# A change to a kernel

A Trainium2 kernel in raw Bass. Each change is traced through the code before it is run; then its result is given, and at the end why.

## The inputs

From the reference program:

~~~python
D_MODEL = 2048
BATCH = 1
SEQ = 512
DEPTH = 1
DEC_BATCH = 8
DEC_SEQ = 1
PAST_LEN = 4096
PAGE_SIZE = 128
N_GROUPS = 4
G_WIDTH = D_MODEL // N_GROUPS
A_CONV = 3
RET_HEADS = 4
RET_DK = G_WIDTH // RET_HEADS
RET_DV = G_WIDTH // RET_HEADS
RET_CHUNK = 128
ROPE_BASE = 10000.0
RWKV_HEAD = 64
RWKV_HEADS = G_WIDTH // RWKV_HEAD
W_LORA = 64
A_LORA = 64
G_LORA = 128
SHIFT_W = 3 * G_WIDTH + W_LORA + A_LORA + G_LORA
RWKV_GN_EPS = 64e-5
D_CONV = 31
N_MEM = 256
XA_HEADS = 4
XA_HD = D_MODEL // XA_HEADS
D_FF = 4 * D_MODEL
A_COLS = 3 * G_WIDTH
B_COLS = 4 * G_WIDTH
C_COLS = SHIFT_W
D_COLS = 2 * G_WIDTH
P_IN = A_COLS + B_COLS + C_COLS + D_COLS
EPS = 1e-6
kernel_name = 'hybrid_parallel_groups_decoder_step'
~~~

The reference program's inputs, by name, type and shape:

~~~text
x_prompt: float32 [1, 512, 2048]
x_sample: float32 [8, 1, 2048]
mem_prompt: float32 [1, 256, 2048]
state_conv_a: float32 [1, 8, 2, 512]
state_ret: float32 [1, 8, 4, 128, 128]
state_shift: float32 [1, 8, 1792]
state_wkv: float32 [1, 8, 8, 64, 64]
state_conv_d: float32 [1, 8, 30, 512]
cache_mem_k: float32 [1, 8, 256, 4, 512]
cache_mem_v: float32 [1, 8, 256, 4, 512]
g_mix: float32 [1, 2048]
w_in: float32 [1, 2048, 6400]
conv_a_w: float32 [1, 3, 512]
mu_c: float32 [1, 1792]
w0: float32 [1, 512]
w2: float32 [1, 64, 512]
a0: float32 [1, 512]
a2: float32 [1, 64, 512]
g2: float32 [1, 128, 512]
k_k: float32 [1, 512]
k_a: float32 [1, 512]
r_k: float32 [1, 512]
lnx_g: float32 [1, 512]
lnx_b: float32 [1, 512]
conv_d_w: float32 [1, 31, 512]
conv_d_b: float32 [1, 512]
ln_d_g: float32 [1, 512]
ln_d_b: float32 [1, 512]
w_out: float32 [1, 2048, 2048]
g_xa: float32 [1, 2048]
g_mem: float32 [1, 2048]
wq_x: float32 [1, 2048, 2048]
wk_x: float32 [1, 2048, 2048]
wv_x: float32 [1, 2048, 2048]
wo_x: float32 [1, 2048, 2048]
g_mlp: float32 [1, 2048]
w_up: float32 [1, 2048, 8192]
w_down: float32 [1, 8192, 2048]
g_final: float32 [2048]
~~~

## The kernel

This version passes the check below. Parts that the changes do not touch are left out, as marked.

~~~python
from contextlib import ExitStack
import numpy as np
import concourse.bass as bass
from concourse import mybir
F32 = mybir.dt.float32
F32R = mybir.dt.float32r
ACT = mybir.ActivationFunctionType
ALU = mybir.AluOpType
AX = mybir.AxisListType.X
P = 128
DM = 2048
KT = DM // P
# ... lines 13 to 15 left out
H2 = T // 2
# ... lines 17 to 31 left out
FB = 8
# ... lines 33 to 40 left out
UPG = FB * QT
DQ = KT // 4
GROUPS = UPG + FB * DQ
# ... lines 44 to 104 left out
CST = {}
# ... lines 106 to 113 left out
OFF_ACC = OFF_RSTD + T
OFF_SQ = OFF_ACC + T
OFF_STG = OFF_SQ + 2 * T
OFF_MISC = OFF_STG + 2 * T
OFF_Y = W_COLS - KT * T
# ... lines 119 to 123 left out
    def done(self, ins):
        self.n += 1
        ins.then_inc(self.sem, 1)
        self.eng.wait_ge(self.sem, self.base + self.n)
# ... lines 128 to 130 left out
def program(nc, A, O):
    ctx = ExitStack()
    with ctx:
        sems = {}
        def S(name):
            if name not in sems:
                sems[name] = ctx.enter_context(nc.semaphore(name))
            return sems[name]
        def at(kind, name):
            parts = ("x", "o", "m", "f") if kind in ("sq", "acc") else ("mem", "x", "y", "o", "a", "m")
            return parts.index(name) * (KT + (kind == "acc"))
# ... lines 142 to 149 left out
        ones, epst = (sb(n, [P, CST[n][1]]) for n in ("ones", "eps"))
# ... lines 151 to 173 left out
        sb("after", [P, 2 * FT * T - 2 * KT * NM])
        gp = ctx.enter_context(nc.psum_tensor("gp", [P, 2, 2, 512], F32))
        mp = ctx.enter_context(nc.psum_tensor("mp", [P, 4, 512], F32))
# ... lines 177 to 190 left out
        def pr(name, j):
            c = PRM[name][0] + j
            return prm[:, c:c + 1]
# ... lines 194 to 196 left out
        acc = wk(OFF_ACC, T)
        rstd = wk(OFF_RSTD, T)
        sq = wk(OFF_SQ, 2, T)
# ... lines 200 to 501 left out
        def b_dve(dve, h, step):
# ... lines 503 to 531 left out
            if step == 7:
# ... lines 533 to 536 left out
                for c in range(1, nrc):
                    mine(f"s{c - 1}")
                    V.scalar_tensor_tensor(out=b_s[:, c, :], in0=b_s[:, c - 1, :], scalar=gam[h] ** RC, in1=mp[:, 2, c * RC:(c + 1) * RC],
                                           op0=ALU.mult, op1=ALU.add).then_inc(updates, 1)
# ... lines 541 to 551 left out
            if step == 9:
                dve.wait_ge(products, ret(RET_PE, h, "mean"))
                mine("os")
                V.scalar_tensor_tensor(out=halves(b_o), in0=mp[:, 0:2, 0:H2], scalar=-1.0 / RC, in1=halves(b_o), op0=ALU.mult, op1=ALU.add).then_inc(updates, 1)
            if step == 10:
                dve.wait_ge(copies, ret(RET_ACT, h, "std"))
                V.reciprocal(b_t, b_t).then_inc(updates, 1)
# ... lines 559 to 579 left out
        def act_in(act, lane, u):
# ... lines 581 to 594 left out
            if u == 39:
                for j in range(GT):
                    act.wait_ge(S("norm_xc"), j + 1)
                    nc.scalar.activation(d_t[:, j, :], d_c[:, j, :], ACT.Square).then_inc(S("norm_sq"), 1)
# ... lines 599 to 743 left out
        def c_act(act, lane):
# ... lines 745 to 754 left out
            for n in range(2):
                act.wait_ge(S("c_turned"), n + 1)
                nc.scalar.activation(cs_T[:, 16 * n:16 * n + 16, :], w_banks[1][:, 2 * n:2 * n + 2, :].rearrange("p q (b j) -> p (q b) j", b=8),
                                     ACT.Copy).then_inc(S("c_t"), 1)
            def ahead(i):
# ... lines 760 to 763 left out
                nc.scalar.activation(g_iv, c_ld[:, :, ts], ACT.Exp, scale=-1.0).then_inc(S("wkv_gates"), 1)
            def main(i, z, step):
# ... lines 766 to 771 left out
                if step == 1:
                    act.wait_ge(products, nth(BY_PE, i, "bk"))
                    nc.scalar.activation(w_nat[z][:, 0:2, :, :], quarter(z, 0), ACT.Copy).then_inc(copies, 1)
                for l in range(1, LEVELS):
                    if step == 2 * l + 1:
                        act.wait_ge(products, nth(BY_PE, i, f"W{l}"))
                        nc.scalar.activation(w_W[z], quarter(z, 0, 0), ACT.Copy).then_inc(copies, 1)
                        if i == NCH - 1 and l < LEVELS - 1:
# ... lines 780 to 782 left out
                            for k in Y_ORDER[3 * l - 3:3 * l]:
                                nc.scalar.activation(xh[:, k, :], Y[:, k, :], ACT.Copy).then_inc(S("xh"), 1)
                if step == 12:
                    act.wait_ge(products, nth(BY_PE, i, "rhs"))
                    nc.scalar.activation(w_Y[z], quarter(z, 1, 0), ACT.Copy).then_inc(copies, 1)
                if step == 13:
                    act.wait_ge(products, nth(BY_PE, i, "sol"))
                    nc.scalar.activation(w_UD[z][:, 0, :, :], quarter(z, 0, 0), ACT.Copy, scale=-1.0).then_inc(copies, 1)
# ... lines 791 to 797 left out
            def square(j):
                act.wait_ge(S("norm_xc"), base("c", "xc") + j + 1)
                nc.scalar.activation(c_t[:, j, :], c_o[:, j, :], ACT.Square).then_inc(S("norm_sq"), 1)
            def root(j):
# ... lines 802 to 812 left out
        def c_pe(pe, early):
# ... lines 814 to 932 left out
            def var(j):
                pe.wait_ge(S("norm_sq"), base("c", "sq") + j + 1)
# ... lines 935 to 972 left out
        def c_dve(dve, lane):
# ... lines 974 to 1032 left out
            def main(i, z, step):
# ... lines 1034 to 1038 left out
                def both(m):
# ... lines 1040 to 1042 left out
                if step == 1:
                    dve.wait_ge(products, nth(BY_PE, i, "AB"))
                    V.tensor_tensor(AB, quarter(z, 2), both(m_lt[:, :]), ALU.mult).then_inc(updates, 1)
# ... lines 1046 to 1051 left out
                    V.tensor_tensor(RR, quarter(z, 3), both(m_le[:, :]), ALU.mult).then_inc(updates, 1)
# ... lines 1053 to 1069 left out
                if step == 13:
# ... lines 1071 to 1073 left out
                    V.tensor_tensor(x_dS, c_S, w_end[:, i % 4, :].unsqueeze(2).broadcast_to([P, GT, CH]), ALU.mult).then_inc(updates, 1)
                if step == 14:
# ... lines 1076 to 1079 left out
                    V.tensor_tensor(c_S, quarter(z, 2, 1), x_dS, ALU.add).then_inc(updates, 1)
            def with_bonus(i, z, step):
# ... lines 1082 to 1096 left out
                if step == 9 and i < GT:
                    dve.wait_ge(S("c_bonus"), 3 * i + 2)
                    V.tensor_scalar(Y[:, 8 + i, :], Y[:, 8 + i, :], pr("lnx_b", i), None, ALU.add).then_inc(S("c_bonus"), 1)
# ... lines 1100 to 1103 left out
            def center(j):
                dve.wait_ge(S("norm_mean"), base("c", "mean") + j + 1)
                V.scalar_tensor_tensor(out=halves(c_o[:, j, :]), in0=mp[:, 0:2, 0:H2], scalar=-1.0 / 64,
                                       in1=halves(c_o[:, j, :]), op0=ALU.mult, op1=ALU.add).then_inc(S("norm_xc"), 1)
            def scale(j):
# ... lines 1109 to 1111 left out
                V.scalar_tensor_tensor(out=c_o[:, j, :], in0=c_o[:, j, :], scalar=pr("lnx_g", j), in1=Y[:, 8 + j, :],
                                       op0=ALU.mult, op1=ALU.add).then_inc(S("c_sum"), 1)
# ... lines 1114 to 1127 left out
        def act_mix(act, lane):
            c_act(act, lane)
            for k in Y_ORDER[-GT:]:
                act.wait_ge(S("c_done"), k - 7)
                nc.scalar.activation(xh[:, k, :], Y[:, k, :], ACT.Copy).then_inc(S("xh"), 1)
# ... lines 1133 to 1136 left out
        HT = KT // 4
# ... lines 1138 to 1172 left out
        def act_exp(act, h):
            act.wait_ge(S("t_bias"), h + 1)
            for t in range(NT):
                nc.scalar.activation(p_r[:, t, :], mp[:, t // 2, (t % 2) * NM:(t % 2 + 1) * NM], ACT.Exp, scale=XA_SCALE,
                                     bias=p_m[:, 1, t:t + 1], accum_out=p_m[:, 2, t:t + 1]).then_inc(S("t_exp"), 1)
        def act_sample_exp(act, h):
            act.wait_ge(S("s_bias"), h + 1)
            nc.scalar.activation(s_r, mp[:, 3, 0:NM], ACT.Exp, scale=XA_SCALE, bias=s_m[:, 1:2],
# ... lines 1181 to 1269 left out
        def dve_back(dve, lane, h):
            dve.wait_ge(S("s_back"), h + 1)
            rows = mp[:, 2, :].rearrange("p (d j r) -> p d j r", d=HT, j=4)
            lane.done(nc.vector.tensor_copy(Y[:, h * HT:(h + 1) * HT, NP:NP + 4], rows[:, :, :, 0]))
            lane.tell(nc.vector.tensor_copy(Y[:, h * HT:(h + 1) * HT, NP + 4:NP + 8], rows[:, :, :, 1]), S("s_out"), h + 1)
        def dve_norm(dve, lane, h):
# ... lines 1276 to 1280 left out
            lane.done(V.reciprocal(p_m[:, 2, :], p_m[:, 2, :]))
            lane.tell(V.tensor_tensor(p_r, p_r, p_m[:, 2, :].unsqueeze(2).broadcast_to([P, NT, NM]), ALU.mult), S("t_norm"), h + 1)
# ... lines 1283 to 1289 left out
        def dve_sample_norm(dve, lane, h):
# ... lines 1291 to 1295 left out
            lane.done(V.reciprocal(s_m[:, 2:3], s_m[:, 2:3]))
# ... lines 1297 to 1334 left out
        D = wk(OFF_Y, KT * T).rearrange("p (d q m t n) -> p d q m t n", d=DQ, q=2, m=2, t=2)
        acc_f, rstd_f = wk(0, 2, H2), wk(T, 2, H2)
        sq_f = wk(2 * T, 2, 2, 2 * H2)
        sq_l = wk(6 * T, 2, 2, 2, H2)
        s_f = wk(10 * T, 2, T)
        u_landed = [S(f"u_landed{b}") for b in range(2)]
        u_first = [S(f"u_first{c}") for c in range(4)]
        landed_sem = raw_landed + [S("raw4_landed")]
# ... lines 1343 to 1348 stand in the diff
            if g < UPG:
                return len(EV_UP) * g + EV_UP.index(what) + 1
            return len(EV_UP) * UPG + len(EV_DOWN) * (g - UPG) + EV_DOWN.index(what) + 1
        def D_tile(k):
            return D[:, k // 4, k % 4 // 2, k % 2, :, :].rearrange("p t n -> p (t n)")
        def raw_of(r):
            return raw4[:, :] if r % DEEP == RING else raw[:, r % DEEP, :]
        def sums_of(n):
# ... lines 1357 to 1388 left out
        def _(sp):
# ... lines 1390 to 1418 left out
            for w in range(4 * KT):
# ... lines 1420 to 1423 left out
                if w == 8:
                    sp.wait_ge(S("xl"), KT + at("xl", "o"))
                    sp.wait_ge(S("ss"), 3)
# ... lines 1427 to 1443 left out
            for g in range(GROUPS):
                for a in (A11, A21, A22, A12):
# ... lines 1446 to 1462 left out
                    else:
                        f, dq = (g - UPG) // DQ, (g - UPG) % DQ
                        n = f * KT + 4 * dq + (a in (A21, A22))
# ... lines 1466 to 1470 left out
        def _(pool):
            pool.wait_ge(lo_ready, RING)
            for i in range(1, U_MLP // RING):
                if i == U_OUT // RING + 1:
                    pool.wait_ge(S("wkv_updates0"), nth(BY_DVE, NCH - 2, "S"))
                    pool.wait_ge(S("wkv_updates1"), nth(BY_DVE, NCH - 1, "S"))
                    for m, k in enumerate(Y_ORDER[:-GT]):
                        pool.wait_ge(S("xh"), at("xh", "y") + m + 1)
# ... lines 1479 to 1491 left out
            for dq in range(DQ):
                pool.wait_ge(S("u_stored0"), 32 * (UPG // 2))
                if dq:
                    pool.wait_ge(S("u_stored1"), 32 * (UPG // 2))
                nc.gpsimd.memset(D[:, dq, :, :, :, :], 0.0).then_inc(S("m_zero"), 1)
            for g in range(UPG, GROUPS - DQ):
                f, dq = (g - UPG) // DQ + 1, (g - UPG) % DQ
                pool.wait_ge(unit_done, U_MLP + SEVEN * g)
                for i in range(2 * dq, min(2 * dq + 2, SEVEN)):
                    u_load(f, i)
                if UPG < g <= UPG + DQ:
                    dq = g - UPG - 1
                    pool.wait_ge(m_evac, ev(UPG + dq, "d_fin"))
                    pool.wait_ge(S(f"x_spilled{dq}"), 32)
                    if dq:
# ... lines 1507 to 1512 stand in the diff
                pe.wait_ge(evac, t + 1)
                last_unit = len(units) - 1
                for q, (s, k0) in enumerate(units):
                    pe.wait_ge(lo_ready, u + (q + 1))
                    for kt in range(UK):
                        if ready is not None:
                            pe.wait_ge(ready, base + k0 + kt + 1)
# ... lines 1520 to 1538 left out
            def gemm_tile(name, n, t0, u0, moving=x_moving, cols=two, then=None, each=None):
                product(n + t0, n % 2, ((2 * (n % 2), 0), (2 * (n % 2) + 1, UK)), 2 * n + u0, moving, cols,
                        S("xl") if n == 0 else None, at("xl", name), then, each)
            def sum_squares(name, n, cols):
                pe.wait_ge(S("acc"), n + at("acc", name))
                for h, (c0, c1) in enumerate(cols):
                    last = nc.tensor.matmul(mp[:, h, 0:c1 - c0], ones[:, :], acc[:, c0:c1], start=True, stop=True)
# ... lines 1546 to 1567 left out
            def gram(k):
                for b in range(2):
                    rows = Mm[:, k, b * P:(b + 1) * P]
                    last = nc.tensor.matmul(mp[:, b, 0:P], rows, rows, start=(k == 0), stop=(k == KT - 1))
                if k == KT - 1:
                    last.then_inc(S("gram"), 1)
            def sum_diagonal(q):
                if q == 0:
                    pe.wait_ge(S("norm_consts"), 48)
                    pe.wait_ge(S("diagonal"), 1)
                    nc.tensor.matmul(mp[:, 0, 0:NM], ones[:, :], acc[:, 0:NM], start=True, stop=True).then_inc(S("ss"), 1)
            for n in range(2 * KT):
                gemm_tile("mem", n, 0, U_KV, m_moving, mem, then=sum_diagonal if n == 1 else None, each=gram if n == 0 else None)
                if n == KT + 4:
                    sum_squares("x", KT + 1, two).then_inc(S("ss"), 1)
# ... lines 1583 to 1590 left out
            def out_tile(n, i):
                k = Y_ORDER[i]
                q, kt = k // UK, k % UK
                pe.wait_ge(S("xl"), at("xl", "y") + i + 1)
# ... lines 1595 to 1612 left out
            for n in range(KT):
                gemm_tile("o", n, t0 + KT, U_Q, then=(lambda q, n=n: pe_attn(pe, 2 * (n - HT) + q)) if n >= HT else None)
                if n == 0:
                    sum_squares("o", KT + 1, two).then_inc(S("ss"), 1)
# ... lines 1617 to 1621 left out
            part(0, 0, 0, UK, at("xl", "a"))
            pe_probs(pe, 3)
            part(0, 1, 0, UK // 2, at("xl", "a"))
# ... lines 1625 to 1631 left out
            part(0, 1, UK // 2, UK, at("xl", "a")).then_inc(unit_done, 2)
# ... lines 1633 to 1643 left out
            def seven_up(g):
                z = g % 2
                for i, bank in enumerate((pa(z), pc_(z), pb(z), pd(z), pc_(z), pa(z), pd(z))):
                    pe.wait_ge(S("m_lo"), SEVEN * g + i + 1)
                    if g == 0:
                        pe.wait_ge(S("xl"), at("xl", "m") + i + 1)
# ... lines 1650 to 1653 left out
                    if i == 1 and g == 1:
                        pe.wait_ge(S("root"), 5)
                    if i == 1 and g >= 2:
                        pe.wait_ge(m_evac, ev(g - 2, "cross"))
                    if i == 2 and g >= 2:
                        pe.wait_ge(m_evac, ev(g - 2, "u2"))
                    if i == 4:
                        pe.wait_ge(m_evac, ev(g, "w"))
                    if i == 5:
                        pe.wait_ge(S("m_t"), g + 1)
                    if i == 6:
                        pe.wait_ge(m_evac, ev(g, "c22"))
                    chain(g, i, bank, 0, UK, xs_hi[i], xs_lo[i], i < 4).then_inc(unit_done, 1)
                    if g == 0 and i == 3:
                        pe.wait_ge(S("acc"), KT + 1 + at("acc", "m"))
                        for h, (c0, c1) in enumerate(two):
                            last = nc.tensor.matmul(mp[:, 2 + h, 0:H2], ones[:, :], acc[:, c0:c1], start=True, stop=True)
                        last.then_inc(S("ss"), 1)
            def seven_down(g):
                d = g - UPG
                f, dq = d // DQ, d % DQ
                for i, bank in enumerate((two_a, two_c, two_b, two_d, two_c, two_a, two_d)):
# ... lines 1676 to 1678 left out
                    elif dq == 0 and i == 0:
                        pe.wait_ge(u_landed[f % 2], 16 * SEVEN * ((f + 1) // 2))
                    if i == 0:
                        pe.wait_ge(S("m_a"), UPG)
                        if d:
                            pe.wait_ge(m_evac, ev(g - 1, "a_fin"))
                    if i == 1:
                        pe.wait_ge(m_evac, ev(g - 1, "c_fin" if d else "cross"))
                    if i == 2:
                        pe.wait_ge(m_evac, ev(g - 1, "u2"))
                    if i == 3 and d:
                        pe.wait_ge(m_evac, ev(g - 1, "d_fin"))
                    if i == 4:
                        pe.wait_ge(m_evac, ev(g, "w"))
                    if i == 5:
                        pe.wait_ge(S("m_t"), g + 1)
# ... lines 1695 to 1711 stand in the diff
            def split(i, ubase, s):
                act.wait_ge(raw_landed[s], i * 16 + 16 * (ubase // RING + 1))
                if not (isinstance(i, int) and ubase + RING * i < RING):
                    act.wait_ge(unit_done, i * RING + (ubase + s - (RING - 1)))
                nc.scalar.activation(hi[:, s, :], raw[:, s, :], ACT.Copy).then_inc(hi_ready, 1)
            def squares_and_hi(name, src, n, g, do_sq=True):
                for k in range(KT):
                    if k >= 2 and do_sq:
                        act.wait_ge(S("acc"), k + at("acc", name))
                    if do_sq:
                        nc.scalar.activation(sq[:, k % 2, 0:n], src(k), ACT.Square).then_inc(S("sq"), 1)
                    sc = pr(g, k) if g else 1.0
                    nc.scalar.activation(xh[:, k, 0:n], src(k), ACT.Copy, scale=sc).then_inc(S("xh"), 1)
            def root(k, n, mean, cols, to):
                act.wait_ge(S("ss"), k)
                for h, (c0, c1) in enumerate(cols):
                    ins = nc.scalar.activation(to[:, c0:c1], mp[:, h, 0:c1 - c0], ACT.Sqrt, scale=1.0 / mean, bias=epst[:, 0:1])
                    if h < len(cols) - 1:
                        lane.done(ins)
                lane.tell(ins, S("root"), k)
# ... lines 1732 to 1735 left out
            for n, t in (("eps", epst), ("ident", ident), ("ones", ones)):
# ... lines 1737 to 1739 left out
            nc.scalar.activation(sq[:, 0, 0:1], stg[:, 0, 0:1], ACT.Sqrt)
            act.wait_ge(S("prm_loaded"), 16)
            for k in range(KT):
                if k % 4 == 0:
                    act.wait_ge(S(f"mem_loaded{k // 4}"), 16)
                nc.scalar.activation(mh[:, k, :], Mm[:, k, :], ACT.Copy, scale=pr("g_mem", k)).then_inc(S("xh"), 1)
# ... lines 1746 to 1750 left out
            for n in range(2 * KT):
                split(n // 2, U_KV + RING, 2 * (n % 2))
                split(n // 2, U_KV + RING, 2 * (n % 2) + 1)
                if n == 0:
                    act.wait_ge(S("norm_consts"), 48)
                    root(1, NM, DM, ((0, NM),), rstd)
                if n == KT + 6:
                    root(2, T, DM, two, rstdx)
# ... lines 1759 to 1762 left out
                if n < KT:
# ... lines 1764 to 1767 left out
                    nc.scalar.activation(xh[:, n, :], X[:, n, :], ACT.Copy, scale=pr("g_mix", n)).then_inc(S("xh"), 1)
                    if n >= 2:
                        act.wait_ge(S("acc"), n + at("acc", "x"))
                    nc.scalar.activation(sq[:, n % 2, :], X[:, n, :], ACT.Square).then_inc(S("sq"), 1)
            turned_store(KT - 1)
            act.wait_ge(S("xl"), at("xl", "y"))
# ... lines 1774 to 1783 left out
            def hi_of_x(k, g):
                nc.scalar.activation(xh[:, k, :], X[:, k, :], ACT.Copy, scale=pr(g, k)).then_inc(S("xh"), 1)
            def residual(t0, u0, name, g, after):
                for n in range(KT):
# ... lines 1788 to 1795 left out
                    act.wait_ge(S("acc"), n + 1 + at("acc", name))
                    nc.scalar.activation(sq[:, n % 2, :], X[:, n, :], ACT.Square).then_inc(S("sq"), 1)
# ... lines 1798 to 1803 left out
            root(3, T, DM, two, rstd)
            def hi_of_y(h):
                act.wait_ge(S("t_out"), HT * (h + 1))
                act.wait_ge(S("s_out"), h + 1)
                for k in range(h * HT, (h + 1) * HT):
                    nc.scalar.activation(xh[:, k, :], Y[:, k, :], ACT.Copy).then_inc(S("xh"), 1)
# ... lines 1810 to 1821 left out
            def load_back(c):
                act.wait_ge(S("xl"), at("xl", "a") + 4 * c + 4)
# ... lines 1824 to 1827 left out
            def m_hi(n):
                g, i = n // SEVEN, n % SEVEN
                if n >= SEVEN * GROUPS:
# ... lines 1831 to 1836 left out
                nc.scalar.activation(hi_of(n), source(n), ACT.Copy).then_inc(hi_ready, 1)
            def x_hi(i):
                nc.scalar.activation(xs_hi[i], xs_from[i], ACT.Copy).then_inc(S("xh"), 1)
            def square_and_scale(n):
                act.wait_ge(evac, T_O + n + 3)
                nc.scalar.activation(G4[:, n, :], R[:, n, :], ACT.Copy, scale=pr("g_mlp", n)).then_inc(S("gs"), 1)
                act.wait_ge(S("acc"), n + 1 + at("acc", "m"))
                nc.scalar.activation(sq[:, n % 2, :], R[:, n, :], ACT.Square).then_inc(S("sq"), 1)
# ... lines 1845 to 1860 left out
            def hid_square(g):
                z = g % 2
                act.wait_ge(S("m_relu"), g + 1)
                nc.scalar.activation(F[:, z, 0:4, :], F[:, z, 0:4, :], ACT.Square).then_inc(S("m_sq"), 1)
            def u_hi(g):
# ... lines 1866 to 1869 left out
                nc.scalar.activation(uh[:, g % 2, :, :], F[:, g % 2, 1:8, :], ACT.Copy).then_inc(S("m_uhi"), 1)
# ... lines 1871 to 1876 left out
            def first_copy(g):
                act.wait_ge(unit_done, U_MLP + SEVEN * g + 1)
                if g < UPG:
                    if g:
                        act.wait_ge(m_evac, ev(g - 1, "cross"))
                    nc.scalar.activation(u2[:, 0, :], pa(g % 2), ACT.Copy).then_inc(S("m_t"), 1)
                else:
                    act.wait_ge(m_evac, ev(g - 1, "cross" if g == UPG else "du"))
                    nc.scalar.activation(u2, two_a, ACT.Copy).then_inc(S("m_t"), 1)
            def last_copy(g):
                act.wait_ge(unit_done, U_MLP + SEVEN * g + 6)
                if g >= 2:
                    act.wait_ge(S(f"u_stored{g % 2}"), 32 * (g // 2))
# ... lines 1890 to 1895 stand in the diff
            x_hi(3)
            first_copy(0)
            m_hi(4)
            act.wait_ge(S("xl"), at("xl", "m") + 1)
            x_hi(4)
            m_hi(5)
            act.wait_ge(S("xl"), at("xl", "m") + 5)
            x_hi(5)
            m_hi(6)
            act.wait_ge(S("xt"), 4)
            act.wait_ge(S("ss"), 4)
            act.wait_ge(S("x_spilled3"), 32)
            for h in range(2):
                nc.scalar.activation(rsw[:, 1 - h, :], mp[:, 2 + h, 0:H2], ACT.Sqrt, scale=1.0 / DM, bias=epst[:, 0:1]).then_inc(S("root"), 1)
# ... lines 1910 to 1913 left out
            m_hi(9)
            for g in range(1, GROUPS):
                n = SEVEN * g
                m_hi(n + 3)
                first_copy(g)
                m_hi(n + 4)
                if g <= UPG:
                    hid_square(g - 1)
# ... lines 1922 to 1927 stand in the diff
                    u_store(g - 1)
                m_hi(n + 8)
                if g < UPG:
# ... lines 1931 to 1944 stand in the diff
                nc.scalar.activation(sq_l[:, t, :, :, :], D[:, last, :, :, t, :], ACT.Square).then_inc(S("sq"), 1)
                act.wait_ge(S("sq"), at("sq", "f") + DQ + 1 - t)
                for k in range(4 * last, KT):
                    nc.scalar.activation(D_tile(k)[:, H2 * t:H2 * t + H2], D_tile(k)[:, H2 * t:H2 * t + H2], ACT.Copy,
# ... lines 1949 to 1957 stand in the diff
            act.wait_ge(S("stored1"), 16 * (2 * KT + 8) // 2 + 16)
        @block.vector
        def _(dve):
            lane = Lane(dve, S("dve_lane"))
            nc.vector.memset(stg[:, 0, 0:1], 0.0).then_inc(evac, 2)
            nc.vector.memset(stg[:, 0, 1:2], 0.0).then_inc(S("stored0"), 16)
            nc.vector.memset(stg[:, 1, 0:1], 0.0).then_inc(S("stored1"), 16)
            dve.wait_ge(evac, 2)
# ... lines 1966 to 1968 left out
            def accumulate(name, k, n):
                dve.wait_ge(S("sq"), (k + 1) + at("sq", name))
                dve.wait_ge(S("acc"), (k + 1) + at("acc", name))
                nc.vector.tensor_tensor(acc[:, 0:n], acc[:, 0:n], sq[:, k % 2, 0:n], ALU.add).then_inc(S("acc"), 1)
            def lows(name, src, n, g, do_sq=True):
                if do_sq:
                    nc.vector.memset(acc[:, 0:n], 0.0).then_inc(S("acc"), 1)
                for k in range(KT):
                    dve.wait_ge(S("xh"), (k + 1) + at("xh", name))
                    if g:
                        nc.vector.scalar_tensor_tensor(out=xl[:, k, 0:n], in0=src(k), scalar=pr(g, k), in1=xh[:, k, 0:n].bitcast(F32),
# ... lines 1980 to 1984 left out
            def invert(k, n, r):
                dve.wait_ge(S("root"), k)
                lane.done(nc.vector.reciprocal(r[:, 0:n], r[:, 0:n]))
            def stage_tile(n, t0, u0, cols, scale):
# ... lines 1989 to 1993 left out
                if cols == NM:
                    nc.vector.tensor_tensor(stg[:, s, 0:NM], gp[:, s, 0, 0:NM], scale[:, 0:NM], ALU.mult).then_inc(evac, 1)
                else:
                    nc.vector.tensor_tensor(halves(stg[:, s, :]), gphalf(s), halves(scale[:, :]), ALU.mult).then_inc(evac, 1)
# ... lines 1998 to 2002 left out
            for k in range(KT):
                dve.wait_ge(S("xh"), k + 1)
                nc.vector.scalar_tensor_tensor(out=ml[:, k, :], in0=Mm[:, k, :], scalar=pr("g_mem", k), in1=mh[:, k, :].bitcast(F32),
# ... lines 2006 to 2012 left out
            nc.vector.tensor_tensor(acc[:, 0:NM].rearrange("p (b t) -> p b t", b=2), mp[:, 0:2, 0:P], over(ident[:, :], 2, P),
                                    ALU.mult).then_inc(S("diagonal"), 1)
            invert(1, NM, rstd)
            nc.vector.memset(acc[:, :], 0.0).then_inc(S("acc"), 1)
            for n in range(2 * KT):
# ... lines 2018 to 2020 left out
                if n < KT:
                    dve.wait_ge(S("xh"), n + 1 + at("xh", "x"))
                    nc.vector.scalar_tensor_tensor(out=xl[:, n, :], in0=X[:, n, :], scalar=pr("g_mix", n), in1=xh[:, n, :].bitcast(F32),
# ... lines 2024 to 2038 left out
            dve.wait_ge(S("xl"), at("xl", "y") + KT - GT)
            for i, k in enumerate(Y_ORDER):
                if i >= KT - GT:
                    dve.wait_ge(S("xh"), at("xh", "y") + i + 1)
                    nc.vector.tensor_tensor(xl[:, k, :], Y[:, k, :], xh[:, k, :].bitcast(F32), ALU.subtract).then_inc(S("xl"), 1)
            dve.wait_ge(S("x_again"), 32)
            def low_of_x(name, k, g):
                dve.wait_ge(S("xh"), (k + 1) + at("xh", name))
                nc.vector.scalar_tensor_tensor(out=xl[:, k, :], in0=X[:, k, :], scalar=pr(g, k), in1=xh[:, k, :].bitcast(F32),
                                               op0=ALU.mult, op1=ALU.subtract).then_inc(S("xl"), 1)
            def residual(u0, name, g):
                nc.vector.memset(acc[:, :], 0.0).then_inc(S("acc"), 1)
                for n in range(KT):
# ... lines 2052 to 2058 left out
                    nc.vector.tensor_tensor(x, gphalf(n % 2), x, ALU.add).then_inc(evac, 1)
# ... lines 2060 to 2065 left out
            def low_of_y(h):
                for k in range(h * HT, (h + 1) * HT):
                    dve.wait_ge(S("xh"), (k + 1) + at("xh", "a"))
# ... lines 2069 to 2092 left out
            V.memset(acc[:, :], 0.0).then_inc(S("acc"), 1)
            def add_residual(n):
# ... lines 2095 to 2098 left out
                V.tensor_tensor(x, gphalf(n % 2), x, ALU.add).then_inc(evac, 1)
            def m_sum(g, i):
                n = SEVEN * g + i
                if g >= GROUPS:
                    return
                low_slot_free(dve, n)
                if i == 1:
                    landed(dve, g, A21)
                    landed(dve, g, A22)
                    a, b, op = raw_of(4 * g + A21), raw_of(4 * g + A22), ALU.add
# ... lines 2109 to 2119 left out
            def m_low(n):
                if n >= SEVEN * GROUPS:
# ... lines 2122 to 2126 left out
            def x_low(i):
                dve.wait_ge(S("xh"), at("xh", "m") + i + 1)
                V.tensor_tensor(xs_lo[i], xs_from[i], xs_hi[i].bitcast(F32), ALU.subtract).then_inc(S("xl"), 1)
            def u_two(g):
# ... lines 2131 to 2133 left out
                V.tensor_tensor(u2[:, 0, :], pb(z), u2[:, 0, :], ALU.add).then_inc(m_evac, 1)
                dve.wait_ge(m_evac, ev(g, "u2"))
                V.tensor_tensor(w_c, u2[:, 0, :], pc_(z), ALU.subtract).then_inc(m_evac, 1)
            def c_22(g):
                z = g % 2
                dve.wait_ge(unit_done, U_MLP + SEVEN * g + 4)
                dve.wait_ge(m_evac, ev(g, "w"))
# ... lines 2141 to 2144 left out
                V.tensor_tensor(F[:, z, 2, :], w_c, pd(z), ALU.subtract).then_inc(m_evac, 1)
            def c_cross(g):
                z = g % 2
                dve.wait_ge(unit_done, U_MLP + SEVEN * g + 7)
                V.tensor_tensor(F[:, z, 0:2, :], u2[:, 0:1, :].broadcast_to([P, 2, H2]), mp[:, 2 * z:2 * z + 2, 0:H2],
                                ALU.subtract).then_inc(m_evac, 1)
            def relu_scale(g):
                z = g % 2
                dve.wait_ge(m_evac, ev(g, "cross"))
                dve.wait_ge(S("m_a"), g + 1)
                f4 = F[:, z, 0:4, :].rearrange("p (a b) n -> p a (b n)", a=2)
                V.scalar_tensor_tensor(out=f4, in0=f4, scalar=0.0, in1=rsw.rearrange("p b n -> p (b n)").unsqueeze(1).broadcast_to([P, 2, T]),
                                       op0=ALU.max, op1=ALU.mult).then_inc(S("m_relu"), 1)
            def u_sums(g):
                z = g % 2
                dve.wait_ge(S("m_sq"), g + 1)
                V.tensor_tensor(F[:, z, 4:6, :], F[:, z, 2:4, :], F[:, z, 0:1, :].broadcast_to([P, 2, H2]), ALU.subtract).then_inc(S("m_usum"), 1)
                dve.wait_ge(S("m_usum"), 4 * g + 1)
                V.tensor_tensor(F[:, z, 6, :], F[:, z, 5, :], F[:, z, 2, :], ALU.add).then_inc(S("m_usum"), 1)
# ... lines 2164 to 2169 left out
            def D_part(g, m, t):
                return D[:, (g - UPG) % DQ, :, m, t, :]
            def d_fin(g):
                dve.wait_ge(unit_done, U_MLP + SEVEN * g + 7)
                dve.wait_ge(m_evac, ev(g, "du"))
                V.tensor_tensor(D_part(g, 1, 0), D_part(g, 1, 0), two_d, ALU.subtract).then_inc(m_evac, 1)
            def c_mid(g):
                dve.wait_ge(unit_done, U_MLP + SEVEN * g + 2)
                if g < UPG + DQ:
                    dve.wait_ge(S("m_zero"), g - UPG + 1)
                elif g < UPG + 2 * DQ:
                    dve.wait_ge(S("x_added"), 16 * (g - UPG - DQ + 1))
                if g >= UPG + DQ:
                    dve.wait_ge(m_evac, ev(g - DQ, "c22"))
                V.tensor_tensor(D_part(g, 1, 1), D_part(g, 1, 1), two_c, ALU.subtract).then_inc(m_evac, 1)
            def d_u2(g):
                dve.wait_ge(unit_done, U_MLP + SEVEN * g + 3)
                dve.wait_ge(S("m_t"), g + 1)
                V.tensor_tensor(u2, two_b, u2, ALU.add).then_inc(m_evac, 1)
                dve.wait_ge(m_evac, ev(g, "u2"))
                dve.wait_ge(m_evac, ev(g, "w"))
                if g >= UPG + DQ:
                    dve.wait_ge(m_evac, ev(g - DQ, "d_fin"))
                three = D[:, (g - UPG) % DQ, :, :, :, :].rearrange("p q m t n -> p q (m t) n")[:, :, 1:4, :]
                V.tensor_tensor(three, three, u2.unsqueeze(2).broadcast_to([P, 2, 3, H2]), ALU.add).then_inc(m_evac, 1)
            def d_mid(g):
                dve.wait_ge(unit_done, U_MLP + SEVEN * g + 4)
                dve.wait_ge(m_evac, ev(g, "du"))
                V.tensor_tensor(D_part(g, 1, 1), D_part(g, 1, 1), two_d, ALU.subtract).then_inc(m_evac, 1)
            def c_fin(g):
                dve.wait_ge(unit_done, U_MLP + SEVEN * g + 5)
                dve.wait_ge(m_evac, ev(g, "du"))
                V.tensor_tensor(D_part(g, 0, 1), D_part(g, 0, 1), two_c, ALU.subtract).then_inc(m_evac, 1)
            def a_fin(g):
                dve.wait_ge(unit_done, U_MLP + SEVEN * g + 6)
                if g >= UPG + DQ:
                    dve.wait_ge(m_evac, ev(g - DQ, "a_fin"))
                V.tensor_tensor(D_part(g, 0, 0), D_part(g, 0, 0), two_a, ALU.add).then_inc(m_evac, 1)
            def add_squares(dq):
                dve.wait_ge(S("sq"), at("sq", "f") + dq + 1)
                lane.tell(V.tensor_tensor(s_f, sq_f[:, 0, :, :], sq_f[:, 1, :, :], ALU.add), S("m_final"), dq + 1)
                both = acc_f.rearrange("p t n -> p (t n)")
                if dq == 0:
# ... lines 2213 to 2232 stand in the diff
            m_sum(0, 1)
            m_low(0)
            dve.wait_ge(S("gs"), UK)
            dve.wait_ge(unit_done, U_O + 31)
            V.tensor_tensor(t_new, g_half[0][0], g_half[0][1], ALU.subtract).then_inc(S("xt"), 1)
            x_low(0)
            m_sum(0, 2)
            x_low(1)
# ... lines 2241 to 2245 left out
            V.tensor_tensor(t_two, t_three, g_half[0][0], ALU.add).then_inc(S("xt"), 1)
# ... lines 2247 to 2268 left out
            dve.wait_ge(S("root"), 5)
            lane.done(V.reciprocal(rsw, rsw))
# ... lines 2271 to 2289 left out
            for g in range(UPG, GROUPS):
# ... lines 2291 to 2295 left out
                else:
                    d_fin(g - 1)
# ... lines 2298 to 2305 left out
                d_u2(g)
                m_low(n + 6)
                if g == UPG:
                    u_low(g - 1)
                d_mid(g)
                m_low(n + 7)
                m_sum(g + 1, 1)
                c_fin(g)
# ... lines 2314 to 2328 stand in the diff
    a = np.asarray(a)
    a = a.reshape(a.shape[:-1] + (a.shape[-1] // P, P))
    return np.moveaxis(np.moveaxis(a, -1, 0), -1, 1)
def _untile(a):
    a = np.moveaxis(np.moveaxis(a, 1, -1), 0, -1)
    return a.reshape(a.shape[:-2] + (-1,))
def _units(w, k_tiles):
    k, n = w.shape
    u = w.reshape(k_tiles // UK, UK, P, n // P, P).transpose(3, 0, 2, 1, 4)
    return u.reshape(-1, P, UK * P)
def _layout(i):
# ... lines 2340 to 2345 left out
    prm["g_final"] = _tiles(i["g_final"])
# ... lines 2347 to 2395 left out
~~~

## The check

Each version is built for the chip and then run in the instruction-level simulator with its race detector on. The run must end, and the outputs must be finite and agree with the reference within bounds. A version can fail by a data race, a semaphore race, a deadlock, NaN or inf, wrong values, a read of memory that it has not written, or a refusal by the build. The simulator fills memory that was never written with NaN and refuses most reads of bytes that still belong to an earlier tile.

## Change 1, to the kernel above

~~~diff
--- before.py
+++ after.py
@@ -1343,6 +1343,7 @@
         landed_base = [16 * (U_MLP // RING)] * RING + [0]
         T_O = 2 * KT + IN_T + 2 * KT
         m_evac = S("m_evac")
+        pool_steps = S("m_zero")
         EV_UP = ("u2", "w", "c22", "cross")
         EV_DOWN = ("w", "u2", "du", "c22", "c_fin", "a_fin", "d_fin")
         def ev(g, what):
@@ -1507,6 +1508,19 @@
                         pool.wait_ge(S("x_added"), 16 * dq)
                     pool.dma_start(D[:, dq, :, :, :, :].rearrange("p q m t n -> p (q m) (t n)"), xt[:, 4 * dq:4 * dq + 4, :],
                                    accum_op=ALU.add, max_dma_last_dim=4 * T).then_inc(S("x_added"), 16)
+            both = acc_f.rearrange("p t n -> p (t n)")
+            pool.wait_ge(S("acc"), at("acc", "f") + 1)
+            pool.wait_ge(S("sq"), at("sq", "f") + DQ - 1)
+            nc.gpsimd.tensor_tensor(s_f, sq_f[:, 0, :, :], sq_f[:, 1, :, :], ALU.add).then_inc(pool_steps, 1)
+            pool.wait_ge(pool_steps, DQ + 1)
+            nc.gpsimd.tensor_tensor(s_f[:, 0, :], s_f[:, 0, :], s_f[:, 1, :], ALU.add).then_inc(pool_steps, 1)
+            pool.wait_ge(pool_steps, DQ + 2)
+            nc.gpsimd.tensor_tensor(both, both, s_f[:, 0, :], ALU.add).then_inc(S("acc"), 1)
+            for t in (1, 0):
+                pool.wait_ge(S("root"), 9 - 2 * t)
+                pool.wait_ge(S("m_gf"), 4 * DQ + 4 * (1 - t))
+                rows = D[:, DQ - 1, :, :, t, :].rearrange("p q m n -> p (q m) n")
+                nc.gpsimd.tensor_tensor(rows, rows, rstd_f[:, t:t + 1, :].broadcast_to([P, 4, H2]), ALU.mult).then_inc(pool_steps, 1)
         @block.tensor
         def _(pe):
             def product(t, par, units, u, moving, cols, ready=None, base=0, then=None, each=None):
@@ -1695,17 +1709,22 @@
                     if i == 6:
                         pe.wait_ge(m_evac, ev(g, "c22"))
                     for q in range(2):
+                        if g == GROUPS - 1 and i == 6 and q == 1:
+                            pe.wait_ge(m_evac, ev(g, "c_fin"))
+                            pe.wait_ge(S("acc"), at("acc", "f") + 3)
+                            nc.tensor.matmul(mp[:, 1, 0:H2], ones[:, :], acc_f[:, 1, :], start=True, stop=True).then_inc(S("ss"), 1)
                         last = chain(g, i, bank[:, q, :], QT * q, QT, ub[:, f % 2, UPOS[i], 0, :, :], ub[:, f % 2, UPOS[i], 1, :, :], i < 4)
                     last.then_inc(unit_done, 1)
             for g in range(UPG):
                 seven_up(g)
             for g in range(UPG, GROUPS):
                 seven_down(g)
-            for h in (1, 0):
-                pe.wait_ge(S("acc"), at("acc", "f") + 2 - h)
-                if h == 1:
-                    pe.wait_ge(m_evac, ev(GROUPS - 1, "c_fin"))
-                nc.tensor.matmul(mp[:, h, 0:H2], ones[:, :], acc_f[:, h, :], start=True, stop=True).then_inc(S("ss"), 1)
+            nc.tensor.matmul(mp[:, 0, 0:H2], ones[:, :], acc_f[:, 0, :], start=True, stop=False)
+            pe.wait_ge(S("sq"), at("sq", "f") + DQ + 1)
+            for q in range(2):
+                for m in range(2):
+                    last = nc.tensor.matmul(mp[:, 0, 0:H2], ones[:, :], sq_l[:, 0, q, m, :], start=False, stop=q + m == 2)
+            last.then_inc(S("ss"), 1)
         @block.scalar
         def _(act):
             lane = Lane(act, S("act_lane"))
@@ -1890,6 +1909,16 @@
                 else:
                     act.wait_ge(S(f"x_spilled{g}"), 32)
                 nc.scalar.activation(F[:, g % 2, 3, :], pa(g % 2), ACT.Copy).then_inc(S("m_a"), 1)
+            def final_square(g):
+                dq = g - 1 - (GROUPS - DQ)
+                act.wait_ge(m_evac, ev(g - 1, "d_fin"))
+                if dq:
+                    act.wait_ge(S("m_final"), dq)
+                nc.scalar.activation(sq_f, D[:, dq, :, :, :, :].rearrange("p q m t n -> p q m (t n)"), ACT.Square).then_inc(S("sq"), 1)
+            def final_gains(dq):
+                act.wait_ge(S("sq"), at("sq", "f") + dq + 1)
+                for k in range(4 * dq, 4 * dq + 4):
+                    nc.scalar.activation(D_tile(k), D_tile(k), ACT.Copy, scale=pr("g_final", k)).then_inc(S("m_gf"), 1)
             act.wait_ge(S("xt"), 3)
             x_hi(2)
             m_hi(3)
@@ -1922,6 +1951,8 @@
                 m_hi(n + 5)
                 if g <= UPG:
                     u_hi(g - 1)
+                if g == GROUPS - 1:
+                    final_square(g)
                 m_hi(n + 6)
                 m_hi(n + 7)
                 if g <= UPG:
@@ -1931,14 +1962,9 @@
                     last_copy(g)
                 m_hi(n + 9)
                 if g > GROUPS - DQ:
-                    dq = g - 1 - (GROUPS - DQ)
-                    act.wait_ge(m_evac, ev(g - 1, "d_fin"))
-                    if dq:
-                        act.wait_ge(S("m_final"), dq)
-                    nc.scalar.activation(sq_f, D[:, dq, :, :, :, :].rearrange("p q m t n -> p q m (t n)"), ACT.Square).then_inc(S("sq"), 1)
-                    act.wait_ge(S("sq"), at("sq", "f") + dq + 1)
-                    for k in range(4 * dq, 4 * dq + 4):
-                        nc.scalar.activation(D_tile(k), D_tile(k), ACT.Copy, scale=pr("g_final", k)).then_inc(S("m_gf"), 1)
+                    if g < GROUPS - 1:
+                        final_square(g)
+                    final_gains(g - 1 - (GROUPS - DQ))
             last = DQ - 1
             for t, what in ((1, "c_fin"), (0, "d_fin")):
                 act.wait_ge(m_evac, ev(GROUPS - 1, what))
@@ -1949,9 +1975,14 @@
                                          scale=pr("g_final", k)).then_inc(S("m_gf"), 1)
                 act.wait_ge(S("ss"), 6 - t)
                 nc.scalar.activation(rstd_f[:, t, :], mp[:, t, 0:H2], ACT.Sqrt, scale=1.0 / DM, bias=epst[:, 0:1]).then_inc(S("root"), 1)
+                act.wait_ge(S("acc"), at("acc", "f") + 5 - t)
+                nc.scalar.activation(rstd_f[:, t, :], mp[:, t, 0:H2], ACT.Copy).then_inc(S("root"), 1)
             for t in (1, 0):
-                for c in range(4):
-                    act.wait_ge(S("y_final"), 4 * (1 - t) + c + 1)
+                for c in (0, 1, 3, 2):
+                    if c == 3:
+                        act.wait_ge(pool_steps, DQ + 4 - t)
+                    else:
+                        act.wait_ge(S("y_final"), 3 * (1 - t) + c + 1)
                     act.dma_start(O["y_t"][:, 4 * c:4 * c + 4, H2 * t:H2 * t + H2], D[:, c, :, :, t, :].rearrange("p q m n -> p (q m) n")).then_inc(S("y_stored"), 16)
             act.wait_ge(S("y_stored"), 128)
             act.wait_ge(S("stored0"), 16 * (2 * KT + 8) // 2 + 16)
@@ -2213,20 +2244,23 @@
                     lane.done(V.tensor_tensor(both, s_f[:, 0, :], s_f[:, 1, :], ALU.add))
                     return
                 lane.done(V.tensor_tensor(s_f[:, 0, :], s_f[:, 0, :], s_f[:, 1, :], ALU.add))
-                lane.done(V.tensor_tensor(both, both, s_f[:, 0, :], ALU.add))
+                V.tensor_tensor(both, both, s_f[:, 0, :], ALU.add).then_inc(S("acc"), 1)
             def add_half(t):
+                dve.wait_ge(S("acc"), at("acc", "f") + 2)
                 dve.wait_ge(S("sq"), at("sq", "f") + DQ + 1 - t)
                 s2 = s_f[:, t, :].rearrange("p (m n) -> p m n", m=2)
                 lane.done(V.tensor_tensor(s2, sq_l[:, t, 0, :, :], sq_l[:, t, 1, :, :], ALU.add))
                 lane.done(V.tensor_tensor(s2[:, 0, :], s2[:, 0, :], s2[:, 1, :], ALU.add))
                 V.tensor_tensor(acc_f[:, t, :], acc_f[:, t, :], s2[:, 0, :], ALU.add).then_inc(S("acc"), 1)
+            def invert_half(t):
+                dve.wait_ge(S("root"), 8 - 2 * t)
+                V.reciprocal(mp[:, t, 0:H2], rstd_f[:, t, :]).then_inc(S("acc"), 1)
             def finish_half(t):
-                dve.wait_ge(S("root"), 7 - t)
-                lane.done(V.reciprocal(rstd_f[:, t, :], rstd_f[:, t, :]))
-                for c in range(DQ):
-                    dve.wait_ge(S("m_gf"), 4 * (c + 1) if c < DQ - 1 else 4 * DQ + 4 * (1 - t))
+                dve.wait_ge(S("acc"), at("acc", "f") + 5 - t)
+                for c in range(DQ - 1):
+                    dve.wait_ge(S("m_gf"), 4 * (c + 1))
                     rows = D[:, c, :, :, t, :].rearrange("p q m n -> p (q m) n")
-                    V.tensor_tensor(rows, rows, rstd_f[:, t:t + 1, :].broadcast_to([P, 4, H2]), ALU.mult).then_inc(S("y_final"), 1)
+                    V.tensor_tensor(rows, rows, mp[:, t:t + 1, 0:H2].broadcast_to([P, 4, H2]), ALU.mult).then_inc(S("y_final"), 1)
             for n in range(KT - 1):
                 add_residual(n)
                 accumulate("m", n, T)
@@ -2314,15 +2348,15 @@
                 m_sum(g + 1, 2)
                 m_low(n + 8)
                 if g == GROUPS - 1:
-                    add_squares(DQ - 2)
                     add_half(1)
                 a_fin(g)
                 m_sum(g + 1, 3)
                 if g > GROUPS - DQ and g < GROUPS - 1:
                     add_squares(g - 1 - (GROUPS - DQ))
+            invert_half(1)
             d_fin(GROUPS - 1)
-            add_half(0)
             finish_half(1)
+            invert_half(0)
             finish_half(0)
 _COLS = {"A": (0, 1536), "B": (1536, 3584), "C": (3584, 5376), "D": (5376, 6400)}
 def _tiles(a):
~~~

### Trace

1. Hunks in order.
 - `pool_steps = S("m_zero")`: a second name for the memset counter.
 - Pool tail: the dq=2 sum of `sq_f` into `s_f` and `acc_f`, then the c=3 rows of `D` multiplied by `rstd_f`. Touches `acc`, `sq`, `root`, `m_gf`, `m_zero`.
 - PE: the t=1 sum into `mp[:, 1]` moves inside the last group (i=6, q=1). The t=0 sum into `mp[:, 0]` becomes five accumulating matmuls over `acc_f[:, 0]` and `sq_l[:, 0]`.
 - ACT: `final_square` and `final_gains` are split out, and the last square moves earlier. A Copy from `mp[:, t]` to `rstd_f[:, t]` is added. The output waits change.
 - DVE: `add_squares(2)` and `add_half(0)` go. `add_squares(1)` raises `acc`. `invert_half` writes the reciprocal to PSUM, and `finish_half` reads it there for c=0..2. The tail order changes.

2. Does `acc` still count correctly? The base is `at("acc","f")` = 3·17 = 51.
 - `add_squares(0)` returns before the increment. `add_squares(1)`, in the group GROUPS-2, gives 52.
 - Pool waits for 52 and gives 53. `add_half(1)` waits for `+ 2` = 53 and gives 54. PE waits for `+ 3` = 54.
 - `invert_half(1)` gives 55 and `invert_half(0)` 56. ACT and `finish_half` wait for `+ 5 - t` = 55, then 56.
 Each increment is gated by the one before it, so no wait can be met by a different increment.

3. `sq`: the base is 3·16 = 48. The squares of dq 0, 1, 2 give 49, 50, 51; the last quarter gives 52 for t=1 and 53 for t=0. Pool waits for `+ DQ - 1` = 51, `add_half(1)` for 52, PE for `+ DQ + 1` = 53. All match.

4. `root`: the `rsw` pair ends at 5. Now Sqrt(1)=6, Copy(1)=7, Sqrt(0)=8, Copy(0)=9. `invert_half` waits for `8 - 2 * t`: 6, then 8. Pool waits for `9 - 2 * t`: 7, then 9. `ss` is 5 from the moved matmul and 6 from the last accumulating one (`stop=q + m == 2`). ACT waits for `6 - t`: 5, then 6.

5. `m_zero`: four memsets give 4. The two pool sums give 5 and 6, waited for at `DQ + 1` and `DQ + 2`. The row products give 7 and 8; ACT waits for `DQ + 4 - t`: 7, then 8. The t=0 product cannot be early, since it needs root 9, which needs `acc` 56 and the whole t=1 chain on ACT. `c_mid` asks for at most 4, so the later counts do no harm.

6. `m_gf`: 4, 8, 12 for the three finished quarters, then 16 (t=1) and 20 (t=0). Pool waits for `4 * DQ + 4 * (1 - t)`: 16, then 20. `finish_half` asks for 4, 8, 12. `y_final` runs 1..3, then 4..6, and ACT waits for `3 * (1 - t) + c + 1` for c in 0, 1, 2. Agreed.

7. Can the moved square lock up? `final_square(GROUPS - 1)` has dq=2. It waits for `d_fin` of GROUPS-2, which DVE runs at the start of its last trip, and for `m_final` 2, told by `add_squares(1)` in the trip before. Neither needs `m_hi(n + 6)`, which ACT issues afterwards. The `sq_f` reader of dq=1 is covered by `m_final` 2.

8. Can PE stall for ever at i=6, q=1? It needs `c_fin` and `acc` 54. That needs DVE's `add_half(1)`, which needs pool's 53 (dq=2 square on ACT) and `sq` 52 (ACT after `c_fin`). None of these needs the last `unit_done`. DVE's `a_fin` needs unit 6, already issued, and `invert_half(1)` needs ss 5, issued before the last chain ends. `d_fin(GROUPS - 1)` comes after it on DVE. No cycle appears.

9. Is `mp[:, 1]` free at that moment? The former tail also guarded bank 1 by `c_fin`, and the wait is kept. The open `two_d` chain uses another bank pair, going by the bank waits: `c_fin` releases `two_c`. Bank 0 is written later in PE order, behind the same wait. `acc_f[:, 0]` is final at `acc` 53, and PE has seen 54; `add_half(1)` writes only `acc_f[:, 1]`. In bank 0 the first matmul has `start=True` and four follow with `start=False`, so the sum is formed properly.

10. SBUF overlaps: `acc_f` 0..T, `rstd_f` T..2T, `sq_f` 2T..6T, `sq_l` 6T..10T, `s_f` 10T..12T. Disjoint. DVE hands `s_f` to pool by 52 and takes it back by 53. The Copy overwrites `rstd_f[:, t]` only after the reciprocal that read it (55 or 56). Pool touches SBUF only, so its operands are legal. DVE's row product has one PSUM input, and its fp32 PSUM write is allowed.

11. Who reads bank t after `invert_half(t)`? ACT: `act.wait_ge(S("acc"), at("acc", "f") + 5 - t)`, then Copy from `mp[:, t, 0:H2]`. DVE: the very same threshold in `finish_half(t)`, then `mp[:, t:t + 1, 0:H2]` as in1 of three products. For t=0 DVE issues `invert_half(0)` and then `finish_half(0)`, whose `m_gf` thresholds (at most 12) are long met, since `final_gains(2)` precedes the ACT tail.
 So `acc` 56 releases both engines at once onto bank 0, all 128 partitions. `finish_half` waits for no `root` value, and the Copy waits for nothing that DVE raises afterwards.
 The Trainium skill's page on PSUM states that ScalarE and VectorE on one bank and quadrant together raise `PSUM_COLLISION`, reads against reads included, and that colliding readers mostly get wrong data.

12. Is t=1 safer? DVE has `d_fin(GROUPS - 1)` between, so the Copy usually ends first, but no wait says so: `d_fin` follows PE's last unit and not `root` 7. For t=0 nothing lies between, so the overlap is met on any ordinary schedule. The bytes are only read by both sides, so a detector that looks at write conflicts alone would stay silent.

13. Weighing: counts, deadlock paths, SBUF ownership and legality all close. One fault remains, the unordered ACT and DVE reads of `mp` bank 0 (and formally bank 1). By the chip's rule it is a bank conflict, and the forecast is a failure as a race. The doubt is whether the detector judges two reads of one bank; if not, the version should pass.

Verdict before the run: it fails with a data race (chance of passing: 45 in 100).

### Result

The version failed with a data race.

~~~text
PsumBankConflict: PSUM bank conflict (core 0): DVE READ(mp) and the earlier Activation READ(mp) both use PSUM bank 5, partitions 0-31, and nothing orders them: the earlier instruction is Activation instruction #1376 and engine DVE is only synchronized with Activation instructions through #1375.
Prior Instruction I-32176 : ACT Activation wait:S[acc]>=55 out=[dt.float32@work_set+780:[[38400, 128], [1, 260]]] in=[dt.float32@mp_set+512:[[2048, 128], [1, 260]], 0, 1, 0] func=ActivationFunctionType.Copy  update:S[root]++1
Current Instruction I-37957 : DVE TensorTensor wait:S[m_gf]>=4 out=[dt.float32@work_set+30340:[[38400, 128], [520, 4], [1, 260]]] in=[dt.float32@work_set+30340:[[38400, 128], [520, 4], [1, 260]], dt.float32@mp_set+512:[[2048, 128], [0, 4], [1, 260]]] op=AluOpType.mult  update:S[y_final]++1
~~~

## Trying a fix

Steps 11 to 13 found this. Bank 5 is `mp[:, 1]`, the t=1 case of step 12: ACT's Copy (#1376, waiting for `acc` 55) against the first DVE product (`m_gf` 4). DVE must wait for each Copy's `root`, 7 and 9; the waits through `acc` stay.

~~~diff
--- before.py
+++ after.py
@@ -2258,4 +2258,5 @@
             def finish_half(t):
                 dve.wait_ge(S("acc"), at("acc", "f") + 5 - t)
+                dve.wait_ge(S("root"), 9 - 2 * t)
                 for c in range(DQ - 1):
                     dve.wait_ge(S("m_gf"), 4 * (c + 1))
~~~

With `root` at 7 or 9 the Copy from that bank has completed before any product reads it, for both halves. No cycle arises: each Copy needs only `acc` 55 or 56, raised by `invert_half` earlier on DVE. While DVE reads bank 5, ACT's next Sqrt reads bank 4. The counts do not change. What remains is a second fault that the first stop hid, in the pool products, the accumulated t=0 sum or the left-out lines. Chance of passing: 87 in 100.

The patched version passed the check.

The run confirms that the wait for `root` at 7, then 9, orders both halves; the patched version was not run on a chip. It cures the fault: each product reads the bank only after the Copy from it has ended. It gives up the overlap of each Copy with DVE's products of that half. The kept `acc` wait is now implied by `root`. No other printed place shows the slip.

## Why change 1 failed

The deciding rule is the Trainium skill's, on its PSUM page: two engines must not use one PSUM bank and quadrant at once, reads against reads included. One `acc` value that releases two readers orders neither after the other.

Before the change DVE took the reciprocal inside `rstd_f`, in SBUF, and its products read it there. Only ACT's Sqrt read `mp[:, t]`, so no second reader existed.

The trace in hindsight. Step 11 decided it for t=0, and step 12 extends it to t=1.

Step 13 names both pairs, and the reported one is t=1. The `d_fin(GROUPS - 1)` between, raised in step 12, gives no order, so it could not hide t=1 from a check that goes by synchronization.

The open doubt, whether the detector judges two reads, is settled: it does. The t=0 pair lacked the same wait, though the message does not name it. The patched version passes with both halves ordered by one line, so this check finds no second failure behind the first.

Step 9 took the bank pairs of `two_d` and `two_c` from the waits, since their definitions are left out.

To carry over. When a change moves a shared operand into PSUM, list every engine that reads or writes the same bank and quadrant, and check that the accesses of each two engines are ordered, reads against reads included. One semaphore value that releases two engines orders neither against the other.
